# A change to a kernel

A Trainium2 kernel in Tile. Each change is traced through the code before it is run; then its result is given, and at the end why.

## The inputs

From the reference program:

~~~python
D_MODEL = 1024
BATCH = 1
SEQ = 512
DEPTH = 2
CHUNK = 64
N_MIXERS = 2
N_LAYERS_A = (DEPTH + 1) // 2
N_LAYERS_B = DEPTH // 2
A_HEADS = 8
A_HEAD_DIM = 64
A_V_DIM = 2 * A_HEAD_DIM
Q_BLOCK = 128
T5_BUCKETS = 32
T5_MAX_DIST = 1024
B_HEADS = 16
B_HEAD_DIM = D_MODEL // B_HEADS
LEFT_CHUNKS = 8
BAND = (LEFT_CHUNKS + 1) * CHUNK
MAX_REL = 256
N_EXPERTS = 16
N_GROUPS = 4
E_PER_GROUP = N_EXPERTS // N_GROUPS
TOPK_GROUPS = 1
TOP_K = 2
D_FF_EXPERT = 512
NORM_EPS = 1e-6
NEG_INF = -1e30
kernel_name = "hybrid_diffattn_chunkattn_grouped_moe"
_drawn_inputs = setup_inputs
def setup_inputs(seed: int = 0) -> dict:
    key = jax.random.key(seed)
    ks = jax.random.split(key, 24)
    D, F, E = D_MODEL, D_FF_EXPERT, N_EXPERTS
    nrm = lambda k, shape, s: jax.random.normal(k, shape, jnp.float32) * s
    gain = lambda k, shape: 1.0 + 0.02 * jax.random.normal(k, shape, jnp.float32)
    return {
        "x": nrm(ks[0], (BATCH, SEQ, D), 1.0),
        "c": nrm(ks[1], (BATCH, D), 1.0),
        "ada_w": nrm(ks[2], (DEPTH, D, 6 * D), 0.5 * D ** -0.5),
        "ada_b": nrm(ks[3], (DEPTH, 6 * D), 0.01),
        "norm_mix_g": gain(ks[4], (DEPTH, D)),
        "norm_ffn_g": gain(ks[5], (DEPTH, D)),
        "t5_bias": nrm(ks[6], (T5_BUCKETS, A_HEADS), 0.2),
        "a_w_qkv": nrm(ks[7], (N_LAYERS_A, D, 3 * D), D ** -0.5),
        "a_q_gain": gain(ks[8], (N_LAYERS_A, A_HEAD_DIM)),
        "a_k_gain": gain(ks[9], (N_LAYERS_A, A_HEAD_DIM)),
        "a_lambda": nrm(ks[10], (N_LAYERS_A, 4, A_HEAD_DIM), 0.1),
        "a_subln_g": gain(ks[11], (N_LAYERS_A, A_V_DIM)),
        "a_w_o": nrm(ks[12], (N_LAYERS_A, D, D), D ** -0.5),
        "b_w_qkv": nrm(ks[13], (N_LAYERS_B, D, 3 * D), D ** -0.5),
        "b_q_gain": gain(ks[14], (N_LAYERS_B, B_HEAD_DIM)),
        "b_k_gain": gain(ks[15], (N_LAYERS_B, B_HEAD_DIM)),
        "b_rel_bias": nrm(ks[16], (N_LAYERS_B, B_HEADS, 2 * MAX_REL + 1), 0.2),
        "b_w_o": nrm(ks[17], (N_LAYERS_B, D, D), D ** -0.5),
        "router_w": nrm(ks[18], (D, E), D ** -0.5),
        "router_bias": nrm(ks[19], (E,), 0.01),
        "moe_w_gate": nrm(ks[20], (DEPTH, E, D, F), D ** -0.5),
        "moe_w_up": nrm(ks[21], (DEPTH, E, D, F), D ** -0.5),
        "moe_w_down": nrm(ks[22], (DEPTH, E, F, D), F ** -0.5),
    }
def setup_inputs(seed=0):
    import zlib
    import numpy as np
    out = dict(_drawn_inputs(seed))
    spreads = {}
    factors = {'norm_mix_g': 4.612,
     'a_q_gain': 7.605,
     'a_k_gain': 5.93,
     'a_subln_g': 3.519,
     'b_q_gain': 8.0,
     'b_k_gain': 8.0,
     'b_rel_bias': 4.97}
    for name, (base, spread) in spreads.items():
        noise = np.random.default_rng([zlib.crc32(name.encode()), seed]).standard_normal(out[name].shape)
        drawn = base * np.exp(spread * noise) if base else spread * noise
        out[name] = __import__('jax').numpy.asarray(drawn.astype(out[name].dtype))
    for name, factor in factors.items():
        out[name] = (out[name] * factor).astype(out[name].dtype)
    return out
~~~

## The kernel

This version passes the check below. Parts that the changes do not touch are left out, as marked.

~~~python
import math
from contextlib import ExitStack
import numpy as np
import concourse.bass as bass
import concourse.tile as tile
from concourse import mybir
from concourse._compat import with_exitstack
F32 = mybir.dt.float32
F32R = mybir.dt.float32r
BF = mybir.dt.bfloat16
F16 = mybir.dt.float16
I32 = mybir.dt.int32
AF = mybir.ActivationFunctionType
OP = mybir.AluOpType
AX = mybir.AxisListType
PSUM = bass.MemoryType.PSUM
DRAM = bass.MemoryType.DRAM
D = 1024
S = 512
NT = S // 128
NE = 16
FF = 512
EPS = 1e-6
NEG = -1e30
RELW = 640
OOB = 1024.0
class Ring:
    def __init__(self, nc, pool, tag, bufs):
        self.nc, self.pool, self.tag, self.bufs = nc, pool, tag, bufs
        self.todo, self.ready, self.live = [], [], []
    def add(self, items):
        self.todo.extend(items)
        self.pump()
    def pump(self):
        while len(self.live) < self.bufs and self.todo:
            ap = self.todo.pop(0)
            t = self.pool.tile([128, 2048], F32, tag=self.tag, name=self.tag, bufs=self.bufs)
            self.nc.sync.dma_start(t.rearrange("p (a b) -> p a b", b=ap.shape[-1]), ap)
            self.ready.append(t)
            self.live.append([t, False])
    def take(self):
        return self.ready.pop(0)
    def done(self, t):
        for v in self.live:
            if v[0] is t:
                v[1] = True
        while self.live and self.live[0][1]:
            self.live.pop(0)
        self.pump()
def run_streams(streams):
    live = [[g, float(tot), 0.0] for g, tot in streams]
    while live:
        s = min(live, key=lambda v: v[2] / v[1])
        try:
            s[2] += next(s[0])
        except StopIteration:
            live.remove(s)
# ... lines 58 to 66 left out
):
    nc = tc.nc
    V, A, P, G = nc.vector, nc.scalar, nc.tensor, nc.gpsimd
    ctx.enter_context(tc.manual_schedule())
    const = ctx.enter_context(tc.tile_pool(name="const", bufs=1))
    small = ctx.enter_context(tc.tile_pool(name="small", bufs=3))
    dram = ctx.enter_context(tc.tile_pool(name="dram", bufs=1, space=DRAM))
    ringp = ctx.enter_context(tc.tile_pool(name="ring", bufs=1))
    psum = ctx.enter_context(tc.tile_pool(name="psum", bufs=1, space=PSUM))
    def bank(tag, bufs):
        return psum.tile([128, 512], F32, tag=tag, name=tag, bufs=bufs)
    def bc_row(ap, off, n):
        return bass.AP(tensor=ap.tensor, offset=ap.offset + off, ap=[[0, 128], [1, n]])
    def col(ap, off, p, n=1):
        return bass.AP(tensor=ap.tensor, offset=ap.offset + off, ap=[[n, p], [1, n]])
    def flip(b):
        v = b.rearrange("p (t i) -> p t i", i=128)
        return bass.AP(tensor=v.tensor, offset=v.offset + 127, ap=[list(v.ap[0]), list(v.ap[1]), [-1, 128]])
    bg = []
    def bg_step(n=1):
        for _ in range(n):
            if bg:
                bg.pop(0)()
    def rsqrt(n, src, scale, eps, later=False, out=None):
        m = small.tile([128, n], F32, tag="rq_m", name="rq_m")
        i = small.tile([128, n], I32, tag="rq_i", name="rq_i")
        y = small.tile([128, n], F32, tag="rq_y", name="rq_y") if out is None else out
        t = small.tile([128, n], F32, tag="rq_t", name="rq_t")
        ops = [
            lambda: V.tensor_scalar(m, src, scale, eps, op0=OP.mult, op1=OP.add),
            lambda: V.tensor_scalar(i, m.bitcast(I32), 1, None, op0=OP.logical_shift_right),
            lambda: V.tensor_scalar(y.bitcast(I32), i, -1, 0x5F3759DF, op0=OP.mult, op1=OP.add)]
        ops += 3 * [
            lambda: V.tensor_mul(t, y, m),
            lambda: V.scalar_tensor_tensor(t, t, -0.5, y, op0=OP.mult, op1=OP.mult),
            lambda: V.scalar_tensor_tensor(y, t, 1.5, y, op0=OP.add, op1=OP.mult)]
        if later:
            bg.extend(ops)
# ... lines 105 to 108 left out
    xs = const.tile([128, NT, D], F32)
    x_rows = x.rearrange("b (t p) d -> p (b t) d", p=128)
    for t in range(NT):
        nc.sync.dma_start(xs[:, t, :], x_rows[:, t, :])
    ccol = const.tile([128, 8], F32)
    G.dma_start(ccol, col(c, 0, 128, 8))
    R_A = 3
    ring = Ring(nc, ringp, "ring", R_A)
    def ada_item(l, g, j):
        return bass.AP(tensor=ada_w.tensor, offset=ada_w.offset + (l * D + j) * 6 * D + g * 2048,
                       ap=[[8 * 6 * D, 128], [2048, 1], [1, 2048]])
    def qkv_item(w, blk, q):
        return bass.AP(tensor=w.tensor, offset=w.offset + blk * D + q * 256,
                       ap=[[8 * 3 * D, 128], [3 * D, 8], [1, 256]])
    def wo_item(w, q):
        return bass.AP(tensor=w.tensor, offset=w.offset + q * 256 * D,
                       ap=[[D, 128], [128 * D, 2], [1, D]])
    BLOCKS = []
    for q in range(4):
        BLOCKS += [("qkv", 0, q), ("qkv", 1, q), ("qkv", 2, q)]
        if q == 2:
            BLOCKS.append(("wo", 0, 0))
    BLOCKS += [("wo", 0, 1), ("wo", 0, 2), ("wo", 0, 3)]
    ADA_SEQ = [(0, 1), (0, 2), (1, 0), (1, 1), (1, 2)]
    ada_list = [(l, g, j) for l, g in ADA_SEQ for j in range(8)]
    ada_after = [0, 4, 4] + [3] * 10 + [2, 0, 0]
    def w_item(l, b):
        kind, i, q = b
        if kind == "qkv":
            return qkv_item(a_w_qkv if l == 0 else b_w_qkv, i, q)
        return wo_item(a_w_o if l == 0 else b_w_o, q)
# ... lines 140 to 147 left out
    jp = const.tile([128, 128], I32)
    G.iota(jp, pattern=[[1, 128]], base=0, channel_multiplier=-1)
    ident = const.tile([128, 128], F32)
    V.tensor_scalar(ident, jp, 0.0, None, op0=OP.is_equal)
    before = const.tile([128, 128], F16)
    V.tensor_scalar(before, jp, 0.0, None, op0=OP.is_gt)
    ones_b = const.tile([128, 128], F16)
    V.memset(ones_b, 1.0)
    ones_f = const.tile([128, 1], F32)
    V.memset(ones_f, 1.0)
    slot1 = const.tile([128, 128], F16)
    G.iota(slot1, pattern=[[1, 128]], base=1, channel_multiplier=0,
           allow_small_or_imprecise_dtypes=True)
    lower = const.tile([128, 4, 4], F32)
    V.memset(lower, 0.0)
    for e in range(1, 4):
        V.memset(lower[:, e, 0:e], 1.0)
    tokid = const.tile([128, NT, NE], F32)
    G.iota(tokid, pattern=[[128, NT], [0, NE]], base=-int(OOB), channel_multiplier=1,
           allow_small_or_imprecise_dtypes=True)
    aux = const.tile([128, NT, NE, 2], F16)
    V.tensor_copy(aux[:, :, :, 0], tokid)
    rw = const.tile([128, 8, 32], F32)
    V.memset(rw, 0.0)
    rws = const.tile([128, 8, NE], F32)
    G.dma_start(rws, bass.AP(tensor=router_w.tensor, offset=router_w.offset,
                             ap=[[8 * NE, 128], [NE, 8], [1, NE]]))
    V.tensor_copy(rw[:, :, :NE], rws)
    rb = const.tile([128, NE], F32)
    G.dma_start(rb, bc_row(router_bias, 0, NE))
    gmix = const.tile([128, 2, 8], F32)
    gffn = const.tile([128, 2, 8], F32)
    for l in range(2):
        G.dma_start(gmix[:, l, :], col(norm_mix_g, l * D, 128, 8))
        G.dma_start(gffn[:, l, :], col(norm_ffn_g, l * D, 128, 8))
    qg = const.tile([128, 2, 2], F32)
    for l, (a, b) in enumerate(((a_q_gain, a_k_gain), (b_q_gain, b_k_gain))):
        for h in range(2):
            G.dma_start(qg[64 * h:64 * h + 64, l, 0:1], col(a, 0, 64))
            G.dma_start(qg[64 * h:64 * h + 64, l, 1:2], col(b, 0, 64))
    gain = const.tile([128, 2, 1], F32)
    V.scalar_tensor_tensor(gain, qg[:, :, 0:1], 0.125, qg[:, :, 1:2], op0=OP.mult, op1=OP.mult)
    lambda_init = 0.8 - 0.6 * math.exp(0.0)
    subg = const.tile([128, 128], F32)
    G.dma_start(subg, bc_row(a_subln_g, 0, 128))
    V.tensor_scalar(subg, subg, 1.0 - lambda_init, None, op0=OP.mult)
    lamb = const.tile([128, 4, 64], F32)
    G.dma_start(lamb, bc_row(a_lambda, 0, 256))
    lpr = const.tile([128, 2, 64], F32)
    lam2 = const.tile([128, 4], F32)
    V.tensor_mul(lpr[:, 0, :], lamb[:, 0, :], lamb[:, 1, :])
    V.tensor_mul(lpr[:, 1, :], lamb[:, 2, :], lamb[:, 3, :])
    V.tensor_reduce(lam2[:, 0:2], lpr, axis=AX.X, op=OP.add)
    A.activation(lam2[:, 2:4], lam2[:, 0:2], AF.Exp)
    nlam = const.tile([128, 1], F32)
    V.tensor_sub(nlam, lam2[:, 3:4], lam2[:, 2:3])
    V.tensor_scalar(nlam, nlam, -lambda_init, None, op0=OP.add)
    csil = const.tile([128, 8], F32)
    cth = const.tile([128, 8], F32)
    A.activation(cth, ccol, AF.Exp, scale=-1.0)
    V.tensor_scalar(cth, cth, 1.0, None, op0=OP.add)
    V.reciprocal(cth, cth)
    V.tensor_mul(csil, ccol, cth)
    modd = dram.tile([2, 6 * D], F32, name="modd")
    rowsA = dram.tile([8, RELW], F32, name="rowsA")
    rowsB = dram.tile([16, RELW], F32, name="rowsB")
    rset = tc.tile_pool(name="rset", bufs=1)
    with rset as rp:
        t5s = rp.tile([32, 8], F32)
        G.dma_start(t5s, t5_bias)
        oh = rp.tile([32, RELW], F32)
        G.dma_start(oh, t5_onehot)
        ra = rp.tile([8, RELW], F32)
        for o, n in ((0, 512), (512, 128)):
            b = bank("o", 1)
            P.matmul(b[0:8, :n], t5s, oh[:, o:o + n], start=True, stop=True)
            V.tensor_copy(ra[:, o:o + n], b[0:8, :n])
        G.dma_start(rowsA, ra)
        rbt = rp.tile([16, RELW], F32)
        G.dma_start(rbt[:, 256:RELW], bass.AP(tensor=b_rel_bias.tensor, offset=b_rel_bias.offset,
                                              ap=[[513, 16], [1, RELW - 256]]))
        V.tensor_copy(rbt[:, 0:256], rbt[:, 256:257].to_broadcast([16, 256]))
        G.dma_start(rowsB, rbt)
    wsp = ctx.enter_context(tc.tile_pool(name="wsp", bufs=4))
    def split_half(raw, k, scale=None, eng=V):
        s = slice(1024 * k, 1024 * k + 1024)
        hi = wsp.tile([128, 1024], F32R, tag="whi", name="whi")
        lo = wsp.tile([128, 1024], F32R, tag="wlo", name="wlo")
        if scale is not None:
            V.tensor_mul(raw[:, s], raw[:, s], scale)
        A.activation(hi, raw[:, s], AF.Copy)
        eng.tensor_sub(lo, raw[:, s], hi.bitcast(F32))
        return hi, lo
    mod_ps, adap = {}, []
    mcol = const.tile([128, 2, 4, 8], F32)
    pe_bg = []
    def cols(mr, outs):
        for k in range(2):
            cb = bank("tr", 2)
            for j in range(4):
                P.transpose(cb[0:64, 128 * j:128 * j + 128], mr[:, 4 * k + j:512:8], ident)
            for n, o, g in outs:
                for hf in range(2):
                    V.tensor_copy(o[64 * hf:64 * hf + 64, 4 * k:4 * k + 4], cb[0:64, 32 * (n + hf):512:128])
        for n, o, g in outs:
            if g is not None:
                V.scalar_tensor_tensor(o, o, 1.0, g, op0=OP.add, op1=OP.mult)
    def ada_chunk(l, g, j):
        t = ring.take()
        if j == 0:
            mod_ps[0] = bank("ada", 1)
            ab = adap[0].tile([128, 512], F32, tag="adab", name="adab", bufs=1)
            for n in range(4):
                G.dma_start(ab[32 * n:32 * n + 32, :],
                            bass.AP(tensor=ada_b.tensor,
                                    offset=ada_b.offset + l * 6 * D + g * 2048 + n * 512,
                                    ap=[[0, 32], [1, 512]]))
            mod_ps[1] = ab
        for n in range(4):
            P.matmul(mod_ps[0][32 * n:32 * n + 32, :], csil[:, j:j + 1].to_broadcast([128, 32]),
                     t[:, n * 512:n * 512 + 512], start=(j == 0), stop=(j == 7))
        ring.done(t)
        if j < 7:
            return
        mr = adap[0].tile([128, 512], F32, tag="modrow", name="modrow", bufs=1)
        V.tensor_add(mr, mod_ps[0], mod_ps[1])
        for n in ((), (0, 1), (2, 3))[g]:
            o = g * 2048 + n * 512
            G.dma_start(modd[l:l + 1, o:o + 512], mr[32 * n:32 * n + 1, :])
        outs = ([(0, mcol[:, l, 0, :], None), (2, mcol[:, l, 1, :], gmix[:, l, :])],
                [(2, mcol[:, l, 2, :], None)], [(0, mcol[:, l, 3, :], gffn[:, l, :])])[g]
        pe_bg.append(lambda: cols(mr, outs))
    ssq = const.tile([128, NT, 2], F32)
    def square(t, nb, sq):
        A.activation(sq, xs[:, t, 512 * nb:512 * nb + 512], AF.Square, accum_out=ssq[:, t, nb:nb + 1])
    def first_parts():
        raw = ring.take()
        parts = [split_half(raw, k, eng=G) for k in range(2)]
        ring.done(raw)
        return parts
    def mixer(l, on_x, before_tail, tail_side, first):
        st = ExitStack()
        att = st.enter_context(tc.tile_pool(name="att", bufs=1))
        adap.append(att)
        hst = ExitStack()
        htp = hst.enter_context(tc.tile_pool(name="htp", bufs=1, side="right"))
        hT_hi = htp.tile([128, 8, S], F32R, name="hT_hi")
        hT_lo = htp.tile([128, 8, S], F32R, name="hT_lo")
        xn = [htp.tile([128, D], F32, tag="big", name="big", bufs=4) for _ in range(NT)]
# ... lines 297 to 300 left out
        ss = small.tile([128, NT], F32, tag="ssq", name="ss")
        V.tensor_add(ss, ssq[:, :, 0], ssq[:, :, 1])
        rs = rsqrt(NT, ss, 1.0 / D, EPS)
        for t, b in enumerate(xn):
            if t % 2:
                A.activation(b, xs[:, t, :], AF.Copy, scale=rs[:, t:t + 1])
            else:
                V.tensor_scalar(b, xs[:, t, :], rs[:, t:t + 1], None, op0=OP.mult)
        if l == 0:
            for j in range(8):
                ada_chunk(0, 0, j)
            while pe_bg:
                pe_bg.pop(0)()
        state = {}
        def load_split(i):
            raw = ring.take()
            parts = []
            def piece(k):
                parts.append(split_half(raw, k, state["g1"] if BLOCKS[i][0] == "wo" else None))
                if k == 1:
                    ring.done(raw)
            return parts, piece
        cur = first or first_parts()
        state["cur"] = load_split(1)
        acc = [bank("mm", 2), bank("mm", 2), bank("s", 2), bank("s", 2)]
        raw0 = att.tile([128, NT, 256], F32, tag="g1", name="raw0", bufs=1)
        def acc_j(j):
            wh, wl = cur[j // 4]
            w = slice(256 * (j % 4), 256 * (j % 4) + 256)
            for t in range(NT):
                for i, (a, b) in enumerate(((hT_hi, wh), (hT_lo, wh), (hT_hi, wl))):
                    P.matmul(acc[t][:, :256], a[:, j, 128 * t:128 * t + 128], b[:, w],
                             start=(j == 0 and i == 0), stop=(j == 7 and i == 2))
        for j in range(8):
# ... lines 335 to 338 left out
            f = att.tile([128, 512], F32, tag="hf", name="hf", bufs=2)
            A.activation(hT_hi[:, j, :], b, AF.Identity, scale=sj, bias=bj)
            if j % 2:
                A.activation(f, b, AF.Identity, scale=sj, bias=bj)
            else:
                V.tensor_scalar(f, b, sj, bj, op0=OP.mult, op1=OP.add)
            V.tensor_sub(hT_lo[:, j, :], f, hT_hi[:, j, :].bitcast(F32))
            if j:
# ... lines 347 to 350 left out
        for t in range(NT):
            A.activation(raw0[:, t, :], acc[t][:, :256], AF.Copy)
        qkvT = {}
        Tt = {}
        oT = {}
        def load_T(p):
            if p > 7:
                return
            n = 1 if l == 0 else 2
            rows = rowsA if l == 0 else rowsB
            for i in range(n):
                t = att.tile([128, 512], F32, tag="T", name="T", bufs=4)
                G.dma_start(t, bass.AP(tensor=rows.tensor, offset=rows.offset + (n * p + i) * RELW + 1,
                                       ap=[[1, 128], [1, 512]]))
                G.memset(t[64:128, 448:512], NEG)
                Tt[p, i] = t
        def post_qk(i, q, raw):
            sq = htp.tile([128, NT, 256], F32, tag="big", name="big", bufs=4)
            A.activation(sq, raw, AF.Square)
            ss = small.tile([128, 16], F32, tag="ss", name="ss")
            bg.extend([lambda: None] * 4)
            bg.append(lambda: V.tensor_reduce(ss, sq.rearrange("p t (h d) -> p (t h) d", d=64),
                                              axis=AX.X, op=OP.add))
            r = rsqrt(16, ss, 1.0 / 64, EPS, later=True)
            v3 = raw.rearrange("p t (h d) -> p (t h) d", d=64)
            bg.append(lambda: V.tensor_mul(v3, v3, r[:, :, None].to_broadcast([128, 16, 64])))
            state["post"] = (i, q, raw)
        def main_block(n):
            kind, i, q = BLOCKS[n]
            parts, _ = state["cur"]
            nxt = load_split(n + 1) if n + 1 < len(BLOCKS) else None
            adas = []
            if l == 0:
                adas = [ada_list.pop(0) for _ in range(ada_after[n])]
# ... lines 385 to 390 left out
            def tick():
                nonlocal n_y
                n_y += 1
                bg_step(2)
                if pe_bg and n_y in (3, 5):
                    pe_bg.pop(0)()
                if side and n_y >= slots_[-len(side)] and n_y in slots_:
                    side.pop(0)()
            if kind == "qkv":
                raw = (att if i == 2 else htp).tile([128, NT, 256], F32, tag="v" if i == 2 else "big", name="raw",
# ... lines 401 to 447 left out
        def flush_post():
# ... lines 449 to 452 left out
            t_ = att.tile([128, 2, S], F32, tag="qT" if i == 0 else "kT", name="qkT", bufs=2)
# ... lines 454 to 463 left out
        def main_stream(ns):
            for n in ns:
                for k, cst in enumerate(main_block(n)):
                    yield cst
                    if k == (9 if BLOCKS[n][0] == "qkv" else 5):
                        flush_post()
        def att_stream(q):
            qT, kT, v = qkvT[q, 0], qkvT[q, 1], qkvT[q, 2]
            ohi = att.tile([128, 2, S], F32R, tag="ohi", name="ohi", bufs=2)
            olo = att.tile([128, 2, S], F32R, tag="olo", name="olo", bufs=2)
            oT[q] = (ohi, olo)
            ob = {}
            def scores(pr, qt):
                nk = 128 * (qt + 1)
                st_ = small.tile([128, 6], F32, tag="st", name="st")
# ... lines 479 to 485 left out
                for m in range(2):
                    T = Tt[2 * q + pr, 0 if l == 0 else m]
                    p = att.tile([128, 512], F32, tag="p", name="p", bufs=4)
# ... lines 489 to 496 left out
            def weigh(pr, qt, pl, st_):
# ... lines 498 to 501 left out
                if l == 0:
                    V.tensor_mul(st_[:, 5:6], st_[:, 5:6], nlam)
                    bg_step(1)
                    V.tensor_scalar(p1[:, :nk], p1[:, :nk], st_[:, 5:6], None, op0=OP.mult)
                    bg_step(1)
                    V.scalar_tensor_tensor(p0[:, :nk], p0[:, :nk], st_[:, 4:5], p1[:, :nk],
                                           op0=OP.mult, op1=OP.add)
                    return [p0]
                V.tensor_scalar(p0[:, :nk], p0[:, :nk], st_[:, 4:5], None, op0=OP.mult)
                V.tensor_scalar(p1[:, :nk], p1[:, :nk], st_[:, 5:6], None, op0=OP.mult)
                return pl
            def turn(pr, qt, pl):
                nk = 128 * (qt + 1)
                r = []
                for m, p in enumerate(pl):
                    b = bank("tr", 2)
                    for kt in range(qt + 1):
                        s = slice(128 * kt, 128 * kt + 128)
                        P.transpose(b[:, s], p[:, s], ident)
                    pT = att.tile([128, 512], F32, tag="pT", name="pT", bufs=3)
                    if m == 0:
                        A.activation(pT[:, :nk], b[:, :nk], AF.Copy)
                    else:
                        V.tensor_copy(pT[:, :nk], b[:, :nk])
                    r.append(pT)
                return r
            def values(pr, qt, pT):
                w = 128 // len(pT)
                if qt == 0:
                    ob[pr] = bank("o", 1)
                for m, p in enumerate(pT):
                    o = ob[pr][:, 128 * qt + w * m:128 * qt + w * m + w]
                    for kt in range(qt + 1):
                        P.matmul(o, p[:, 128 * kt:128 * kt + 128],
                                 v[:, kt, 128 * pr + w * m:128 * pr + w * m + w],
                                 start=(kt == 0), stop=(kt == qt))
            def finish_a(pr):
                on = att.tile([128, 4, 128], F32, tag="on", name="on", bufs=2)
                A.activation(on, ob[pr], AF.Copy)
                if l == 0:
                    s4 = small.tile([128, 4], F32, tag="s4", name="s4")
                    osq = att.tile([128, 4, 128], F32, tag="hf", name="hf", bufs=2)
# ... lines 544 to 551 left out
            def finish_b(ohi, olo, pr, on):
                bg_step(len(bg))
                b = bank("tr", 2)
                for t in range(NT):
                    P.transpose(b[:, 128 * t:128 * t + 128], on[:, t, :], ident)
                oh_ = ohi[:, pr, :].rearrange("p (t i) -> p t i", i=128)
                A.activation(oh_, flip(b), AF.Copy)
                V.tensor_sub(olo[:, pr, :].rearrange("p (t i) -> p t i", i=128), flip(b), oh_.bitcast(F32))
# ... lines 560 to 583 left out
        def att_cost():
            return 25.5
        idx = {b: n for n, b in enumerate(BLOCKS)}
        groups = []
        for q in range(4):
            groups.append([idx["qkv", i, q] for i in range(3)] + ([idx["wo", 0, 0]] if q == 2 else []))
        groups.append([idx["wo", 0, 1], idx["wo", 0, 2]])
        load_T(0)
        groups[0] = groups[0][1:]
        post_qk(0, 0, raw0)
        for n, ns in enumerate(groups):
            streams = [(main_stream(ns), 4 * 2600.0 * len(ns) * (1.25 if n == 4 else 1.0))]
            if 1 <= n <= 4:
                streams.append((att_stream(n - 1), att_cost()))
            if n == 1:
                state["g1"] = att.tile([128, D], F32, tag="g1", name="g1", bufs=1)
# ... lines 600 to 602 left out
            if n == 4:
                state["finish_b"](*state.pop("fin"))
            if n == 3:
                hst.close()
                before_tail()
        return st, main_stream([idx["wo", 0, 3]])
    def weights_items(l):
        def gu(w, e, h):
            return bass.AP(tensor=w.tensor, offset=w.offset + (l * NE + e) * D * FF + h * 4 * FF,
                           ap=[[8 * FF, 128], [FF, 4], [1, FF]])
        def dn(e, h):
            return bass.AP(tensor=moe_w_down.tensor,
                           offset=moe_w_down.offset + (l * NE + e) * D * FF + h * 2 * D,
                           ap=[[4 * D, 128], [D, 2], [1, D]])
        it = []
        for e in range(NE + 1):
# ... lines 619 to 622 left out
        slot = []
# ... lines 624 to 627 left out
    R_M, R_N = 4, 5
    first = None
    for l in range(2):
        tp, mst = ExitStack(), ExitStack()
        hs = dram.tile([S, D], F32, name=f"hs{l}")
        yb = dram.tile([2 * S, D], F32, name=f"yb{l}")
        lgps = {}
        srw = small.tile([128, NE], F32, tag="srw", name="srw", bufs=2)
        rstd = small.tile([128, NT], F32, tag="rstd", name="rstd", bufs=2)
        T = {}
        def before_tail():
            T["ring"] = Ring(nc, mst.enter_context(tc.tile_pool(name="mring", bufs=1, side="right")), "mring", R_M)
            T["p"] = tp.enter_context(tc.tile_pool(name="trans", bufs=1, side="right"))
            T["ss"] = small.tile([128, NT], F32, tag="ssx", name="ssx")
            ring.add([a for _, a, w in items if w == 0])
            T["ring"].add([a for _, a, w in items if w == 1])
            if l == 0:
                ring.add([w_item(1, b) for b in BLOCKS])
# ... lines 646 to 648 left out
        def ring_of(w):
            return (ring, T["ring"], T.get("ring2"))[w]
# ... lines 651 to 664 left out
        def on_x(t):
            p = T["p"]
            bg_step(len(bg))
            if t == 0:
                T["rwa"] = p.tile([128, 8, 32], F32, name="rwa")
# ... lines 670 to 676 left out
            hT = p.tile([128, 8, 128], F32, tag="hTr", name="hTr", bufs=1)
            h = p.tile([128, D], F32, tag="h", name="h", bufs=2)
# ... lines 679 to 688 left out
            def rows():
                A.activation(h, xs[:, t, :], AF.Copy, scale=rstd[:, t:t + 1])
                nc.sync.dma_start(hs[128 * t:128 * t + 128, :], h)
# ... lines 692 to 695 left out
            T["lsb"] = p.tile([128, 128], F32, name="lsb")
# ... lines 697 to 705 left out
        mp = mst.enter_context(tc.tile_pool(name="moe", bufs=1))
# ... lines 707 to 709 left out
        sc = rt.tile(E4, F32, name="sc")
# ... lines 711 to 713 left out
        A.activation(sc, sc, AF.Exp, scale=-1.0)
        V.tensor_scalar(sc, sc, 1.0, None, op0=OP.add)
        V.reciprocal(sc, sc)
        sel = rt.tile(E4, F32, name="sel")
        V.tensor_tensor(sel, sc, rb[:, None, :].to_broadcast(E4), op=OP.add)
        s4 = sel.rearrange("p t (g e) -> p (t g) e", e=4)
        def beats(src, n):
            sh = [128, n, 4, 4]
            gt = rt.tile(sh, F16, name=f"gt{n}")
            eq = rt.tile(sh, F16, name=f"eq{n}")
            i0, i1 = src[:, :, None, :].to_broadcast(sh), src[:, :, :, None].to_broadcast(sh)
            rk = rt.tile([128, n, 4], F32, name=f"rk{n}")
            return rk, [
                lambda: V.tensor_tensor(gt, i0, i1, op=OP.is_gt),
                lambda: V.tensor_tensor(eq, i0, i1, op=OP.is_equal),
                lambda: V.tensor_tensor(eq, eq, lower[:, None, :, :].to_broadcast(sh), op=OP.mult),
                lambda: V.tensor_add(gt, gt, eq),
                lambda: V.tensor_reduce(rk, gt, axis=AX.X, op=OP.add)]
        pr6 = rt.tile([128, 16, 6], F32, name="pr6")
        gs = rt.tile([128, NT, 4], F32, name="gs")
# ... lines 734 to 749 left out
        top = rt.tile([128, 16, 4], F32, name="top")
        V.tensor_scalar(top, rk, 2.0, None, op0=OP.is_lt)
        rg_b = rkg.rearrange("p t g -> p (t g)")[:, :, None].to_broadcast([128, 16, 4])
        Mb = rt.tile(E4, F16, name="Mb")
# ... lines 754 to 760 left out
        posm = rt.tile(E4, F32, name="posm")
        ohk = {}
        def choice(k):
            r01 = rt.tile([128, 16, 4], F32, name=f"r{k}")
            ohk[k] = rt.tile(E4, F32, name=f"oh{k}")
            V.tensor_scalar(r01, rk, float(k), None, op0=OP.is_equal)
            V.scalar_tensor_tensor(ohk[k].rearrange("p t (g e) -> p (t g) e", e=4), rg_b, 0.0, r01,
                                   op0=OP.is_equal, op1=OP.mult)
# ... lines 769 to 772 left out
        idx = rt.tile([128, NE, 2], I32, name="idx")
        oneh = {}
        def slot_rows(e):
            o = oneh[e] = mp.tile([128, NT, 128], F16, tag="oneh", name="oneh", bufs=2)
            for t in range(NT):
                V.tensor_scalar(o[:, t, :], slot1, posm[:, t, e:e + 1], None, op0=OP.is_equal)
        def slot_index(e):
            b = bank("tr", 2)
            o = oneh.pop(e)
            for t in range(NT):
                P.matmul(b[:, 0:2], o[:, t, :], aux[:, t, e, :], start=(t == 0), stop=(t == NT - 1))
            V.tensor_scalar(idx[:, e, :], b[:, 0:2], OOB, None, op0=OP.add)
        HG = 3
        hgs = [mp.tile([128, D], F32, tag="hg", name="hg", bufs=HG) for i in range(HG)]
        for t in hgs:
            G.memset(t, 0.0)
        def gather(e):
            G.indirect_dma_start(out=hgs[e % HG], out_offset=None, in_=hs,
                                 in_offset=bass.IndirectOffsetOnAxis(ap=idx[:, e, 0:1], axis=0),
                                 bounds_check=S - 1, oob_is_err=False)
        scats = []
        def scatter(e, y):
            s = G.indirect_dma_start(out=yb, out_offset=bass.IndirectOffsetOnAxis(ap=idx[:, e, 1:2], axis=0),
                                     in_=y, in_offset=None, bounds_check=2 * S - 1, oob_is_err=False)
            for o in scats:
                tc.declare_no_dep(s.ins, o.ins, reason="each row is written by one expert")
            scats.append(s)
# ... lines 800 to 808 left out
        cmax = rt.tile([128, 1], F32, name="cmax")
        V.tensor_reduce(cmax, b2[:, 0:NE], axis=AX.X, op=OP.max)
        flag = rt.tile([1, 1], I32, name="flag")
        V.tensor_copy(flag, cmax[0:1, :])
        g2 = mp.tile([128, D], F32, name="g2")
        G.dma_start(g2, bc_row(modd, l * 6 * D + 5 * D, D))
        w12 = rt.tile([128, 3, NT], F32, name="w12")
        wt = rt.tile(E4, F32, name="wt")
        PAIR = (NE - 2, NE - 1)
        wsl = rt.tile([128, 2], F32, name="wsl")
        spread = {}
        def gate_weights():
            choice(0)
            for k in range(2):
                V.tensor_mul(wt, sc, ohk[k])
                V.tensor_reduce(w12[:, k, :], wt, axis=AX.X, op=OP.add)
            V.tensor_add(w12[:, 2, :], w12[:, 0, :], w12[:, 1, :])
            V.reciprocal(w12[:, 2, :], w12[:, 2, :])
            for k in range(2):
                V.tensor_mul(w12[:, k, :], w12[:, k, :], w12[:, 2, :])
        def pair_rows(e):
            o = mp.tile([128, NT, 128], F32, tag="oneh32", name="oneh32")
            for t in range(NT):
                V.tensor_scalar(o[:, t, :], slot1, posm[:, t, e:e + 1], None, op0=OP.is_equal)
            w = rt.tile([128, 2, NT], F32, tag="wpair", name="wpair")
            for k in range(2):
                V.tensor_mul(w[:, k, :], ohk[k][:, :, e], w12[:, k, :])
            V.tensor_add(w[:, 0, :], w[:, 0, :], w[:, 1, :])
            oneh[e] = o, w
        def pair_weight(e):
            o, w = oneh[e]
            b = bank("tr", 2)
            for t in range(NT):
                P.matmul(b[:, 0:1], o[:, t, :], w[:, 0, t:t + 1], start=(t == 0), stop=(t == NT - 1))
            i = e - PAIR[0]
            V.tensor_copy(wsl[:, i:i + 1], b[:, 0:1])
        def pair_cols(e):
            o, _ = oneh.pop(e)
            b = bank("tr", 2)
            for t in range(NT):
                P.transpose(b[:, 128 * t:128 * t + 128], o[:, t, :], ident)
            spread[e] = mp.tile([128, NT, 128], F32R, name=f"spread{e - PAIR[0]}")
            A.activation(spread[e], b, AF.Copy)
        hgT, gps, ups, he, heT = {}, {}, {}, {}, {}
        def turned(src, k, n):
            b = bank("tr", 2)
            for j in range(4):
                P.transpose(b[:, 128 * j:128 * j + 128], src[:, 4 * k + j:n * 128:n], ident)
            return b
        def t_rows(src, k, f):
            b = turned(src, k, 8)
            for j in range(4):
                A.activation(f[:, j, :], b[:, 128 * j:128 * j + 128], AF.Identity,
                             scale=mcol[:, l, 3, 4 * k + j:4 * k + j + 1],
                             bias=mcol[:, l, 2, 4 * k + j:4 * k + j + 1])
        def t_parts(src):
            hi = mp.tile([128, 8, 128], F32R, tag="hgTh", name="hgTh")
            lo = mp.tile([128, 8, 128], F32R, tag="hgTl", name="hgTl")
            for k in range(2):
                s = slice(4 * k, 4 * k + 4)
                f = mp.tile([128, 4, 128], F32, tag="hgTf", name="hgTf")
                t_rows(src, k, f)
                A.activation(hi[:, s, :], f, AF.Copy)
                V.tensor_sub(lo[:, s, :], f, hi[:, s, :].bitcast(F32))
            return hi, lo
        def t_mid(src, pool):
            d = pool.tile([128, 4, 128], F32, tag="heT", name="heT")
            A.activation(d, turned(src, 0, 4), AF.Copy)
            return d
        def three(o, lh, ll, wh, wl, first, last):
            for i, (a, b) in enumerate(((lh, wh), (ll, wh), (lh, wl))):
                P.matmul(o, a, b, start=(first and i == 0), stop=(last and i == 2))
        def half(lhs, tag):
            b = bank(tag, 2)
            for k in range(4):
                wh, wl = split_q.pop(0)
                for j in range(2):
                    w = slice(512 * j, 512 * j + 512)
                    three(b, lhs[0][:, 2 * k + j, :], lhs[1][:, 2 * k + j, :], wh[:, w], wl[:, w],
                          k == 0 and j == 0, k == 3 and j == 1)
                split_next()
            return b
        def act1(g, pool):
            t = pool.tile([128, FF], F32, tag="th", name="th", bufs=2 if pool is mp else 1)
            A.activation(t, g, AF.Tanh, scale=0.5)
            V.scalar_tensor_tensor(t, t, 1.0, g, op0=OP.add, op1=OP.mult)
            return t
        def act2(t, u, pool):
            V.scalar_tensor_tensor(t, t, 0.5, u, op0=OP.mult, op1=OP.mult)
            return t
        def evac_y(banks, pool):
            y = pool.tile([128, D], F32, tag="y", name="y", bufs=2 if pool is mp else 1)
            for nb in range(2):
                s = slice(512 * nb, 512 * nb + 512)
                V.tensor_mul(y[:, s], banks[nb], g2[:, s])
            return y
        def overflow():
            cv = nc.values_load(flag[0:1, 0:1], min_val=0, max_val=S)
            with tc.If(cv > 128):
                with tc.tile_pool(name="ovf", bufs=1, side="right") as op_:
                    pe4 = op_.tile([128, NT], F32, name="pe4")
                    ax4 = op_.tile([128, NT, 2], F16, name="ax4")
                    ps4 = op_.tile([128, NT], F32, name="ps4")
                    oho = op_.tile([128, NT, 128], F16, name="oho")
                    hgo = op_.tile([128, D], F32, name="hgo")
                    ixo = op_.tile([128, 2], I32, name="ixo")
                    G.memset(hgo, 0.0)
                    with tc.For_i(0, NE, 1) as ev:
# ... lines 917 to 920 left out
                        def chunk(i, h):
                            n = 2 if i == 2 else 4
                            w = op_.tile([128, 2048], F32, tag="wo", name="wo", bufs=2)
                            w = w.rearrange("p (a b) -> p a b", a=n)
                            nc.sync.dma_start(w, wsrc[i][:, n * h:n * h + n, :])
                            return w
                        for s in range(1, NT):
# ... lines 928 to 937 left out
                            hTo = op_.tile([128, 8, 128], F32, tag="hTo", name="hTo")
# ... lines 939 to 958 left out
        def add_rows():
            cp = cst.enter_context(tc.tile_pool(name="comb", bufs=1, side="right"))
            for t in range(NT):
                for k in range(2):
                    y = cp.tile([128, D], F32, name=f"yc{t}{k}")
                    nc.sync.dma_start(y, yb[k * S + 128 * t:k * S + 128 * t + 128, :])
                    bg.append(lambda t=t, k=k, y=y: add(t, k, y))
        def add(t, k, y):
            if k == 0:
                V.scalar_tensor_tensor(xs[:, t, :], y, w12[:, k, t:t + 1], xs[:, t, :], op0=OP.mult, op1=OP.add)
            else:
                A.activation(y, y, AF.Copy, scale=w12[:, k, t:t + 1])
                G.tensor_add(xs[:, t, :], xs[:, t, :], y)
        TILES = [(t, nb) for nb in range(2) for t in range(NT)]
        ysplit, cb = {}, {}
        def split_y(e, banks):
            i = e - PAIR[0]
            y = mp.tile([128, D], F32, tag="y", name="y", bufs=2)
            hi = wsp.tile([128, D], F32R, tag="whi", name="whi")
            lo = wsp.tile([128, D], F32R, tag="wlo", name="wlo")
# ... lines 979 to 986 left out
        def combine(e, tiles):
            for c in tiles:
                t, nb = c
                if e == PAIR[0]:
                    n = TILES.index(c) // 2
                    cb[c] = bank(("mm", "s", "tr", "o" if c == TILES[6] else "ada")[n], 2 if n < 3 else 1)
                for k in range(2):
                    P.matmul(cb[c], spread[e][:, t, :], ysplit[e][k][:, 512 * nb:512 * nb + 512],
                             start=(e == PAIR[0] and k == 0), stop=(e == PAIR[1] and k == 1))
        def next_slots(e):
# ... lines 997 to 1002 left out
            if e == 2:
                z = mp.tile([128, D], F32, tag="y", name="z", bufs=2)
# ... lines 1005 to 1012 left out
        T["ring2"] = Ring(nc, rst.enter_context(tc.tile_pool(name="mring2", bufs=1, side="right")), "mring2", R_N)
        T["ring2"].add([a for _, a, w in items if w == 2])
        hgT[0] = t_parts(hgs[0])
        for e in range(NE + 1):
# ... lines 1017 to 1027 left out
            if e:
                f = t_mid(he.pop(e - 1), mp)
                heT[e - 1] = [f]
                if e - 1 not in PAIR:
                    hi = mp.tile([128, 2, 128], F32R, tag="heTh", name="heTh")
                    lo = mp.tile([128, 2, 128], F32R, tag="heTl", name="heTl")
# ... lines 1034 to 1075 left out
        for c in TILES:
# ... lines 1077 to 1080 left out
            if l == 0:
                square(t, nb, mp.tile([128, 512], F32, tag="th", name="sq", bufs=2))
# ... lines 1083 to 1086 left out
def _t5_onehot():
    rel = np.arange(RELW) - S
    nb, mx = 16, 8
    n = np.abs(rel)
    nf = np.maximum(n, 1).astype(np.float32)
    large = mx + (np.log(nf / np.float32(mx)) / np.float32(math.log(1024 / mx)) * np.float32(nb - mx)).astype(np.int32)
    b = np.where(rel > 0, nb, 0) + np.where(n < mx, n, np.minimum(large, nb - 1))
    return (np.arange(32)[:, None] == b[None, :]).astype(np.float32)
_INS = ["x", "c", "ada_w", "ada_b", "norm_mix_g", "norm_ffn_g", "t5_bias",
# ... lines 1096 to 1098 left out
_OUTS = [((1, S, D), "float32")]
def kernel(**inputs):
# ... lines 1101 to 1107 left out
    for name in _INS + ["t5_onehot"]:
        a = np.ascontiguousarray(ins[name])
        arrays[f"in_{name}_dram"] = a
        args.append(nc.dram_tensor(f"in_{name}_dram", a.shape, mybir.dt.from_np(a.dtype),
                                   kind="ExternalInput").ap())
    for i, (shape, dtype) in enumerate(_OUTS):
        args.append(nc.dram_tensor(f"out_{i}_dram", shape, mybir.dt.from_np(np.dtype(dtype)),
# ... lines 1115 to 1120 left out
~~~

## The check

Each version is built for the chip and then run in the instruction-level simulator with its race detector on. The run must end, and the outputs must be finite and agree with the reference within bounds. A version can fail by a data race, a semaphore race, a deadlock, NaN or inf, wrong values, a read of memory that it has not written, or a refusal by the build. The simulator fills memory that was never written with NaN and refuses most reads of bytes that still belong to an earlier tile. Tile gives a tile its slot at its first write; tiles of one tag take their slots in the order in which the code first writes them, while other ready work may be reordered; a deadlock over slots is found when the kernel is built.

## Change 1, to the kernel above

~~~diff
--- before.py
+++ after.py
@@ -108,10 +108,16 @@
         return y
     xs = const.tile([128, NT, D], F32)
     x_rows = x.rearrange("b (t p) d -> p (b t) d", p=128)
+    ccol = const.tile([128, 8], F32)
+    nc.sync.dma_start(ccol, col(c, 0, 128, 8))
     for t in range(NT):
         nc.sync.dma_start(xs[:, t, :], x_rows[:, t, :])
-    ccol = const.tile([128, 8], F32)
-    G.dma_start(ccol, col(c, 0, 128, 8))
+    csil = const.tile([128, 8], F32)
+    cth = const.tile([128, 8], F32)
+    A.activation(cth, ccol, AF.Exp, scale=-1.0)
+    V.tensor_scalar(cth, cth, 1.0, None, op0=OP.add)
+    V.reciprocal(cth, cth)
+    V.tensor_mul(csil, ccol, cth)
     R_A = 3
     ring = Ring(nc, ringp, "ring", R_A)
     def ada_item(l, g, j):
@@ -167,9 +173,11 @@
            allow_small_or_imprecise_dtypes=True)
     aux = const.tile([128, NT, NE, 2], F16)
     V.tensor_copy(aux[:, :, :, 0], tokid)
+    rset = ExitStack()
+    rp = rset.enter_context(tc.tile_pool(name="rset", bufs=1))
     rw = const.tile([128, 8, 32], F32)
     V.memset(rw, 0.0)
-    rws = const.tile([128, 8, NE], F32)
+    rws = rp.tile([128, 8, NE], F32)
     G.dma_start(rws, bass.AP(tensor=router_w.tensor, offset=router_w.offset,
                              ap=[[8 * NE, 128], [NE, 8], [1, NE]]))
     V.tensor_copy(rw[:, :, :NE], rws)
@@ -191,9 +199,9 @@
     subg = const.tile([128, 128], F32)
     G.dma_start(subg, bc_row(a_subln_g, 0, 128))
     V.tensor_scalar(subg, subg, 1.0 - lambda_init, None, op0=OP.mult)
-    lamb = const.tile([128, 4, 64], F32)
+    lamb = rp.tile([128, 4, 64], F32)
     G.dma_start(lamb, bc_row(a_lambda, 0, 256))
-    lpr = const.tile([128, 2, 64], F32)
+    lpr = rp.tile([128, 2, 64], F32)
     lam2 = const.tile([128, 4], F32)
     V.tensor_mul(lpr[:, 0, :], lamb[:, 0, :], lamb[:, 1, :])
     V.tensor_mul(lpr[:, 1, :], lamb[:, 2, :], lamb[:, 3, :])
@@ -202,17 +210,10 @@
     nlam = const.tile([128, 1], F32)
     V.tensor_sub(nlam, lam2[:, 3:4], lam2[:, 2:3])
     V.tensor_scalar(nlam, nlam, -lambda_init, None, op0=OP.add)
-    csil = const.tile([128, 8], F32)
-    cth = const.tile([128, 8], F32)
-    A.activation(cth, ccol, AF.Exp, scale=-1.0)
-    V.tensor_scalar(cth, cth, 1.0, None, op0=OP.add)
-    V.reciprocal(cth, cth)
-    V.tensor_mul(csil, ccol, cth)
     modd = dram.tile([2, 6 * D], F32, name="modd")
     rowsA = dram.tile([8, RELW], F32, name="rowsA")
     rowsB = dram.tile([16, RELW], F32, name="rowsB")
-    rset = tc.tile_pool(name="rset", bufs=1)
-    with rset as rp:
+    with rset:
         t5s = rp.tile([32, 8], F32)
         G.dma_start(t5s, t5_bias)
         oh = rp.tile([32, RELW], F32)
@@ -252,31 +253,55 @@
         for n, o, g in outs:
             if g is not None:
                 V.scalar_tensor_tensor(o, o, 1.0, g, op0=OP.add, op1=OP.mult)
-    def ada_chunk(l, g, j):
-        t = ring.take()
-        if j == 0:
-            mod_ps[0] = bank("ada", 1)
-            ab = adap[0].tile([128, 512], F32, tag="adab", name="adab", bufs=1)
-            for n in range(4):
-                G.dma_start(ab[32 * n:32 * n + 32, :],
-                            bass.AP(tensor=ada_b.tensor,
-                                    offset=ada_b.offset + l * 6 * D + g * 2048 + n * 512,
-                                    ap=[[0, 32], [1, 512]]))
-            mod_ps[1] = ab
+    def ada_bias(l, g):
+        ab = adap[0].tile([128, 512], F32, tag="adab", name="adab", bufs=1)
         for n in range(4):
-            P.matmul(mod_ps[0][32 * n:32 * n + 32, :], csil[:, j:j + 1].to_broadcast([128, 32]),
-                     t[:, n * 512:n * 512 + 512], start=(j == 0), stop=(j == 7))
-        ring.done(t)
-        if j < 7:
-            return
+            G.dma_start(ab[32 * n:32 * n + 32, :],
+                        bass.AP(tensor=ada_b.tensor, offset=ada_b.offset + l * 6 * D + g * 2048 + n * 512,
+                                ap=[[0, 32], [1, 512]]))
+        return ab
+    def ada_rows(l, g, ps, ab):
         mr = adap[0].tile([128, 512], F32, tag="modrow", name="modrow", bufs=1)
-        V.tensor_add(mr, mod_ps[0], mod_ps[1])
+        V.tensor_add(mr, ps, ab)
         for n in ((), (0, 1), (2, 3))[g]:
             o = g * 2048 + n * 512
             G.dma_start(modd[l:l + 1, o:o + 512], mr[32 * n:32 * n + 1, :])
         outs = ([(0, mcol[:, l, 0, :], None), (2, mcol[:, l, 1, :], gmix[:, l, :])],
                 [(2, mcol[:, l, 2, :], None)], [(0, mcol[:, l, 3, :], gffn[:, l, :])])[g]
         pe_bg.append(lambda: cols(mr, outs))
+    def ada_first():
+        ps, ab = bank("ada", 1), ada_bias(0, 0)
+        for j in range(8):
+            t = ring.take()
+            for n in range(4):
+                P.matmul(ps[32 * n:32 * n + 32, :], csil[:, j:j + 1].to_broadcast([128, 32]),
+                         t[:, n * 512:n * 512 + 512], start=(j == 0), stop=(j == 7))
+            ring.done(t)
+        ada_rows(0, 0, ps, ab)
+    def ada_chunk(l, g, j):
+        t = ring.take()
+        if j == 0:
+            mod_ps[0] = adap[0].tile([128, 2048], F32, tag="adas", name="adas", bufs=1)
+        acc, cj = mod_ps[0], csil[:, j:j + 1]
+        v, g_ = slice(0, 1024), slice(1024, 2048)
+        if j == 0:
+            V.tensor_scalar(acc[:, v], t[:, v], cj, None, op0=OP.mult)
+            G.tensor_scalar(acc[:, g_], t[:, g_], cj, None, op0=OP.mult)
+        else:
+            V.scalar_tensor_tensor(acc[:, v], t[:, v], cj, acc[:, v], op0=OP.mult, op1=OP.add)
+            G.tensor_scalar(t[:, g_], t[:, g_], cj, None, op0=OP.mult)
+            G.tensor_add(acc[:, g_], acc[:, g_], t[:, g_])
+        ring.done(t)
+        if j < 7:
+            return
+        ab = ada_bias(l, g)
+        def total():
+            ps = bank("ada", 1)
+            for n in range(4):
+                P.matmul(ps[32 * n:32 * n + 32, :], ones_f.to_broadcast([128, 32]),
+                         acc[:, 512 * n:512 * n + 512], start=True, stop=True)
+            ada_rows(l, g, ps, ab)
+        pe_bg.append(total)
     ssq = const.tile([128, NT, 2], F32)
     def square(t, nb, sq):
         A.activation(sq, xs[:, t, 512 * nb:512 * nb + 512], AF.Square, accum_out=ssq[:, t, nb:nb + 1])
@@ -307,10 +332,8 @@
             else:
                 V.tensor_scalar(b, xs[:, t, :], rs[:, t:t + 1], None, op0=OP.mult)
         if l == 0:
-            for j in range(8):
-                ada_chunk(0, 0, j)
-            while pe_bg:
-                pe_bg.pop(0)()
+            ada_first()
+            pe_bg.pop(0)()
         state = {}
         def load_split(i):
             raw = ring.take()
@@ -359,7 +382,7 @@
             n = 1 if l == 0 else 2
             rows = rowsA if l == 0 else rowsB
             for i in range(n):
-                t = att.tile([128, 512], F32, tag="T", name="T", bufs=4)
+                t = att.tile([128, 512], F32, tag="T", name="T", bufs=2 + 2 * l)
                 G.dma_start(t, bass.AP(tensor=rows.tensor, offset=rows.offset + (n * p + i) * RELW + 1,
                                        ap=[[1, 128], [1, 512]]))
                 G.memset(t[64:128, 448:512], NEG)
@@ -518,7 +541,7 @@
                     for kt in range(qt + 1):
                         s = slice(128 * kt, 128 * kt + 128)
                         P.transpose(b[:, s], p[:, s], ident)
-                    pT = att.tile([128, 512], F32, tag="pT", name="pT", bufs=3)
+                    pT = att.tile([128, 512], F32, tag="pT", name="pT", bufs=2 + l)
                     if m == 0:
                         A.activation(pT[:, :nk], b[:, :nk], AF.Copy)
                     else:
~~~

### Trace

1. The hunks, in order.
- `ccol` moves to the sync queue. `csil`/`cth` are computed earlier.
- `rset` becomes an ExitStack opened earlier; `rws`, `lamb`, `lpr` move into it.
- `ada_chunk` is split into `ada_bias` (tag `adab`, 1 slot), `ada_rows` (tag `modrow`, 1 slot, and `modd`), `ada_first` (PSUM tag `ada`, 1 bank) and a new `ada_chunk`. The new one accumulates in SBUF (tag `adas`, 1 slot, [128, 2048]) and queues `total` on `pe_bg`.
- The layer 0 start calls `ada_first()` and pops once.
- `T` has 2 slots in layer 0, 4 in layer 1. `pT` has 2, then 3.

2. `ccol`/`csil`. The DMA writes `ccol` before `A.activation(cth, ccol, ...)` reads it, and `V.tensor_mul(csil, ccol, cth)` comes before every chunk. The transfer is a plain fp32 load, which the Trainium skill ("DMA: Bandwidth & Descriptors") allows from SP. Tile orders the reads. Closed.

3. `rset`. Does anything read `rws`, `lamb` or `lpr` after the pool closes? `V.tensor_copy(rw[:, :, :NE], rws)`, the two `lpr` products and the reduce into `lam2` all stand before `with rset:` ends. `with rset:` on an ExitStack keeps `rp` open until the block ends. Closed.

4. `ada_first`. Eight items are taken; four matmuls per item go to partitions 32n..32n+31 of one bank, each quadrant with its own start at j=0 and stop at j=7. The skill's PSUM page keeps groups in different quadrants independent. `ada_rows(0, 0, ...)` appends one `cols`, and `pe_bg.pop(0)()` runs it. The queue is then empty, as the old loop left it. For g=0 the index tuple is `()`, so `modd` is not written here.

5. Operands of the new chunk. `G.tensor_scalar(acc[:, g_], t[:, g_], cj, ...)` and `G.tensor_add` touch only SBUF, fp32. The `v` and `g_` halves are disjoint. The in-place product in `t` is read by the add before `ring.done(t)`. `total` multiplies `ones_f` broadcast to 32 columns with `acc`, 512 columns per matmul, one bank, start and stop both set. The sum over partitions equals the former K sum. The arithmetic closes.

6. `T` and `pT`. In layer 0, `load_T` makes one tile per head pair, in layer 1 two. Two slots for one tile per pair hold the same two pairs as four slots for two. `turn` makes one `pT` in layer 0 and two in layer 1, where three slots serve. Two slots for singles cover one tile in use and one ahead. The call order is partly left out in `att_stream`. No fault shown.

7. Lifetime of `adas`. It has one slot, and a new tile starts at each j=0. The old tile's last readers are the matmuls in `total`, which is no longer run in the chunk but from `pe_bg`. Does `total` always run before the next group's j=0? `tick` pops `pe_bg` only when `n_y in (3, 5)`, before it pops `side`.

8. The counts of `ada_after = [0, 4, 4] + [3] * 10 + [2, 0, 0]`, cumulative after blocks 0..13: 0, 4, 8, 11, 14, 17, 20, 23, 26, 29, 32, 35, 38, 40. Groups end after chunks 8, 16, 24, 32, 40.
- Chunk 7 (j=7) is the last of block 2; chunk 8 (j=0) is the first of block 3.
- Block 5 holds chunks 14, 15, 16: j=6, j=7, then j=0 of the next group.
- Block 8 holds chunks 23, 24, 25: j=7, then j=0, j=1.

9. Can fixed positions satisfy all of these? Let a1<a2<a3 be the ticks of the three chunks of a block. The placement is in left-out lines of `main_block`, but blocks 5 and 8 are both `("qkv", 2, q)` with three chunks. Block 5 needs a pop after a2 and no later than a3. Block 8 needs one after a1 and no later than a2. With pops only at 3 and 5 this forces a1<=2, a2 at 3 or 4, a3>=5. Block 3, also qkv with three chunks, then has chunk 8 at a1<=2, before its first pop. That is safe only if block 2 ran `total` at its own tick 5, so its fourth chunk came by tick 4. The test `n_y >= slots_[-len(side)]` ties the last side entry to the last slot, which makes a fourth chunk by tick 4 incompatible with a third at 5 or later unless placement differs between blocks. No uniform placement satisfies the four boundaries.

10. What happens at a violated boundary. In block 5 or 8, `V.tensor_scalar(acc[:, v], ...)` for the new tile needs the only slot. The old tile is released only after the matmuls of a `total` issued later. Under `tc.manual_schedule()`, Vector stands at that write. Behind it come other Vector instructions, the `eng.tensor_sub(lo, ...)` splits of later weights among them. If `total` falls in the next block, PE may first have to pass matmuls that wait for Vector work behind that write. PE waits for Vector, Vector for the slot, and the slot for PE. This is a cycle over slots.

11. The old code is free of this: its accumulator was the `ada` bank, and its last reader `V.tensor_add(mr, ...)` stood in the j=7 chunk itself, ahead of any next j=0. Only `cols` was deferred, and `modrow` was rewritten eight chunks later. The new `adab` and `modrow` also have about eight chunks between uses, so they are not the first trouble.

12. Second place: `modd`. Columns 2D..3D of layer 0 are now written by `ada_rows` inside the deferred `total` of chunk 7. `state["g1"]` is allocated at n == 1, right after group 0 (blocks 1 and 2). Its load is in left-out lines; if it stands there and `total` slips into block 3, it reads a `modd` row never written. This is possible, but its lines are not shown.

13. Weighing. The one-slot `adas` tile, reused at j=0 while its reader waits in `pe_bg`, fails at some boundary for every uniform tick placement, and the build looks for slot deadlocks. The early `modd` read ranks second, as it rests on an unseen line and would be met in the run. The forecast is a deadlock over the `adas` slot found by the build. The remaining doubt is the hidden placement of chunks in `main_block`.

Verdict before the run: it deadlocks (chance of passing: 17 in 100).

### Result

The version deadlocked.

~~~text
DeadlockException: Deadlock detected!
Tile adas_2191 (needed by I-2193, InstTensorScalarPtr from kernel.py::289) is waiting for a slot of tag 'adas' (without tag= or offset=, a tile's tag is its name) of pool 'att' (bufs=1); all of that tag's slots are held by adas_1568.
Tile ring_2194 (needed by I-2195, InstDMACopy from kernel.py::38) is waiting for a slot of tag 'ring' (without tag= or offset=, a tile's tag is its name) of pool 'ring' (bufs=3); all of that tag's slots are held by ring_1997, ring_2114, ring_2145.
If the tiles on a line above must be live at the same time, raise bufs= for their tag or give some of them another tag.
  line 1139, in kernel: with _tile.TileContext(nc) as tc:
~~~

## Trying a fix

Steps 7 to 10 found it. `adas_2191` is the new one-slot accumulator, first written by I-2193 at line 289. `adas_1568` holds the slot (bufs=1) until a `total` queued on `pe_bg` is issued later. The second line, `ring_2194` behind `ring_1997`, `ring_2114` and `ring_2145`, is likely the refill waiting behind the blocked chunk.

~~~diff
--- before.py
+++ after.py
@@ -282,4 +282,6 @@
         t = ring.take()
         if j == 0:
+            if pe_bg:
+                pe_bg.pop(0)()
             mod_ps[0] = adap[0].tile([128, 2048], F32, tag="adas", name="adas", bufs=1)
         acc, cj = mod_ps[0], csil[:, j:j + 1]
@@ -620,4 +622,6 @@
                 streams.append((att_stream(n - 1), att_cost()))
             if n == 1:
+                if pe_bg:
+                    pe_bg.pop(0)()
                 state["g1"] = att.tile([128, D], F32, tag="g1", name="g1", bufs=1)
                 G.dma_start(state["g1"], bc_row(modd, l * 6 * D + 2 * D, D))
~~~

A pending `total` now issues the last reads of the old `adas` before the next tile is written, at every boundary, without a second 8 KiB slot. At most one `total` or `cols` is queued there, so one pop suffices. The pop before `g1` likewise puts the `modd` write ahead of its likely read. Risks are a `tr` bank held by unseen lines when `cols` is popped, and SBUF space or a later fault not yet reached. These weigh less than the closed fault. Chance of passing: 82 in 100.

The patched version passed the check.

The run confirms the deadlock gone; the patched version was not run on a chip. The patch cures the fault, giving up some delay of `total` or `cols`. "first written by I-2193 at line 289" is false: `V.tensor_scalar(acc[:, v], ...)` on line 288 comes first in the code, and 289 is the Pool write. The load of `g1` from `modd` is printed in the patch, but whether a closure still waits there, and whether at most one does, rest on left-out lines; neither hunk ran alone.

## Why change 1 failed

By the message and the stated check, a tile of a `bufs=1` tag gets its slot at its first write, once the holder is released. So the old tile's last reader must not depend, for example through its data or its engine's order, on work that waits behind that write; in this kernel placing the reader ahead of the write in the code ensures this. Before the change the accumulator was the `ada` bank, read for the last time by `V.tensor_add(mr, ...)` inside the j=7 chunk. The patch restores that order and silences no check.

On a chip. The build stops while the instructions are being ordered, so no program exists and nothing reaches a chip.

The trace in hindsight. The forecast was right. Steps 7 to 10 decided it: one slot, the reader deferred, pops at two ticks. The recount of step 8 holds: 0, 4, 8, 11 and on to 40, with group boundaries at chunks 7/8, 15/16, 23/24 and 31/32.

Step 10's "Vector stands at that write" names one of two writers; by the count from the diff's header, the message's line is Pool's. Its link through the Vector work behind that write is not named in the message, and step 9 rests on the left-out `slots_`. Which boundary failed stays open.

The doubt in step 12 was sound, but the build stopped before any run could meet an early `modd` read. The patched version pops one closure before `g1` is allocated, which guards against it; no run shows whether that pop was needed.

To carry over. When a change defers the last reader of a one-slot tile into a queue of closures, check that every path to the next tile of that tag pops that closure first, or that nothing the deferred reader needs waits behind the next tile's first write. Check also that loads of what the closure writes are issued after it.
